# A change to a kernel

A Trainium2 kernel in raw Bass. Each change is traced through the code before it is run; then its result is given, and at the end why.

## The inputs

From the reference program:

~~~python
D_MODEL = 1024
BATCH = 1
SEQ = 256
DEPTH = 2
DEC_BATCH = 8
DEC_SEQ = 4
PAST_LEN = 2048
PAGE_SIZE = 128
N_MIXERS = 2
N_CONV_LAYERS = (DEPTH + N_MIXERS - 1) // N_MIXERS
N_RET_LAYERS = DEPTH // N_MIXERS
CONV_DIM = D_MODEL
CONV_WIDTH = 3
RET_HEADS = 4
RET_DK = D_MODEL // RET_HEADS
RET_DV = 2 * RET_DK
RET_CHUNK = 128
ROPE_BASE = 10000.0
N_MEM = 256
XA_HEADS = 4
XA_DIM = D_MODEL // XA_HEADS
XA_WIDTH = XA_HEADS * XA_DIM
N_GROUPS = 4
EXPERTS_PER_GROUP = 8
N_EXPERTS = N_GROUPS * EXPERTS_PER_GROUP
TOP_K_IN_GROUP = 2
EXPERT_FF = 256
EPS = 1e-6
CONV_MIX_W = 3 * CONV_DIM
CONV_IN = CONV_MIX_W + XA_WIDTH
CONV_OUT_IN = CONV_DIM + XA_WIDTH
RET_MIX_W = 2 * RET_HEADS * RET_DK + 2 * RET_HEADS * RET_DV
RET_IN = RET_MIX_W + XA_WIDTH
RET_OUT_IN = RET_HEADS * RET_DV + XA_WIDTH
kernel_name = 'hybrid_conv_retention_hmoe_step'
_drawn_inputs = setup_inputs
def setup_inputs(seed: int = 0) -> dict:
    key = jax.random.key(seed)
    ks = jax.random.split(key, 24)
    f32 = jnp.float32
    def nrm(k, shape, scale):
        return jax.random.normal(k, shape, f32) * scale
    return {
        'x_prompt': nrm(ks[0], (BATCH, SEQ, D_MODEL), 1.0),
        'x_sample': nrm(ks[1], (DEC_BATCH, DEC_SEQ, D_MODEL), 1.0),
        'state_conv': nrm(ks[2], (N_CONV_LAYERS, DEC_BATCH, CONV_WIDTH - 1, CONV_DIM), 1.0),
        'state_ret': nrm(ks[3], (N_RET_LAYERS, DEC_BATCH, RET_HEADS, RET_DK, RET_DV), 0.25),
        'cache_mem_k': nrm(ks[4], (DEPTH, DEC_BATCH, N_MEM, XA_HEADS, XA_DIM), 1.0),
        'cache_mem_v': nrm(ks[5], (DEPTH, DEC_BATCH, N_MEM, XA_HEADS, XA_DIM), 1.0),
        'mem_prompt': nrm(ks[6], (BATCH, N_MEM, D_MODEL), 1.0),
        'norm_mix': 1.0 + nrm(ks[7], (DEPTH, D_MODEL), 0.02),
        'norm_ffn': 1.0 + nrm(ks[8], (DEPTH, D_MODEL), 0.02),
        'mem_norm': 1.0 + nrm(ks[9], (DEPTH, D_MODEL), 0.02),
        'w_mem_kv': nrm(ks[10], (DEPTH, D_MODEL, 2 * XA_WIDTH), D_MODEL ** -0.5),
        'conv_w_in': nrm(ks[11], (N_CONV_LAYERS, D_MODEL, CONV_IN), D_MODEL ** -0.5),
        'conv_w': nrm(ks[12], (N_CONV_LAYERS, CONV_WIDTH, CONV_DIM), CONV_WIDTH ** -0.5),
        'conv_w_out': nrm(ks[13], (N_CONV_LAYERS, CONV_OUT_IN, D_MODEL), CONV_OUT_IN ** -0.5),
        'ret_w_in': nrm(ks[14], (N_RET_LAYERS, D_MODEL, RET_IN), D_MODEL ** -0.5),
        'ret_gn': 1.0 + nrm(ks[15], (N_RET_LAYERS, RET_HEADS * RET_DV), 0.02),
        'ret_w_out': nrm(ks[16], (N_RET_LAYERS, RET_OUT_IN, D_MODEL), RET_OUT_IN ** -0.5),
        'moe_w_group': nrm(ks[17], (DEPTH, D_MODEL, N_GROUPS), D_MODEL ** -0.5),
        'moe_w_router': nrm(ks[18], (DEPTH, D_MODEL, N_EXPERTS), D_MODEL ** -0.5),
        'moe_w_gate_up': nrm(ks[19], (DEPTH, N_EXPERTS, D_MODEL, 2 * EXPERT_FF), D_MODEL ** -0.5),
        'moe_w_down': nrm(ks[20], (DEPTH, N_EXPERTS, EXPERT_FF, D_MODEL), EXPERT_FF ** -0.5),
        'final_norm': 1.0 + nrm(ks[21], (D_MODEL,), 0.02),
    }
def setup_inputs(seed=0):
    import zlib
    import numpy as np
    out = dict(_drawn_inputs(seed))
    spreads = {}
    factors = {'mem_norm': 2.768, 'ret_gn': 3.099, 'final_norm': 2.752}
    for name, (base, spread) in spreads.items():
        noise = np.random.default_rng([zlib.crc32(name.encode()), seed]).standard_normal(out[name].shape)
        drawn = base * np.exp(spread * noise) if base else spread * noise
        out[name] = __import__('jax').numpy.asarray(drawn.astype(out[name].dtype))
    for name, factor in factors.items():
        out[name] = (out[name] * factor).astype(out[name].dtype)
    return out
~~~

## The kernel

This version passes the check below. Parts that the changes do not touch are left out, as marked.

~~~python
from contextlib import ExitStack
import numpy as np
import concourse.bass as bass
from concourse import mybir
F32 = mybir.dt.float32
I32 = mybir.dt.int32
U32 = mybir.dt.uint32
ALU = mybir.AluOpType
ACT = mybir.ActivationFunctionType
AX = mybir.AxisListType
P = 128
D = 1024
# ... lines 13 to 15 left out
T = TP + TD
# ... lines 17 to 20 left out
FF = 256
NE, NG = 32, 4
EPG = NE // NG
EPS = 1e-6
SLOT = 4096
R = 7
SPILL = 6
FILL = 1
CAP = 32
PASSES = -(-T // CAP)
PK = 4
PACKS = NE // PK
SPILL_PE = {"picked": 1, "turned": 2, "gate_up": 3, "gates_turned": 4, "act_turned": 5, "rows": 6}
SPILL_DVE = {"began": 1, "selected": 2, "gated": 3, "x_out": 7, "xt_out": 9, "gates_out": 10, "silu": 11, "act": 12,
             "actT_out": 13, "rows_out": 15, "added": 23}
STEP_PE, STEP_DVE = 14, 22
FIRST = ((0, 2), (2, 4), (4, 8))
PIECE = (0, 0, 1, 1, 2, 2, 2, 2)
BIG = 3.0e38
BLK = [(0, 128), (128, 128), (256, 32)]
# ... lines 41 to 47 stand in the diff
        out += [("gu", (l, i, c)) for c in range(4)]
        if l == 0 and i in MEMORY_IN:
            out.append(("kv1", MEMORY_IN[i]))
        out += [("dn", (l, i, n)) for n in range(2)]
    return out
HOLD = 3
RIN_BLOCKS = (2, 3, 5, 6, 8, 9, 11, 12)
SEQ_B = ([("rin", 0)]
         + [x for h in range(H) for x in [("rin", 3 * h + c) for c in (1, 2, 3)] + [("st", 2 * h + f) for f in range(2)]]
         + [("rin", 13)]
         + [("kc1", c) for c in range(4)] + [("vc1", c) for c in range(4)] + [("rout", c) for c in range(6)])
SEQ = SEQ_A + pack_sequence(0) + SEQ_B + pack_sequence(1)
EXTRA = {("gu", (0, 1, 1)): 0, ("gu", (0, 1, 2)): 4, ("gu", (1, 1, 1)): 1, ("gu", (1, 1, 2)): 2, ("gu", (1, 1, 3)): 3,
         ("gu", (0, 0, 3)): 5, ("gu", (1, 0, 3)): 6,
         ("dn", (1, 2, 1)): 8, ("gu", (1, 3, 0)): 9, ("dn", (0, 2, 1)): 10,
         ("dn", (0, 2, 0)): 11}
# ... lines 64 to 70 stand in the diff
                                      (("gu", (1, 1, 3)), 0), (("gu", (1, 1, 3)), 1)),
                  ("dn", (1, 1, 0)): ((("gu", (1, 1, 2)), 0), (("gu", (1, 0, 3)), 1)),
                  ("dn", (1, 1, 1)): ((("gu", (1, 0, 3)), 2), (("gu", (1, 0, 3)), 3), (("gu", (1, 0, 3)), 4)),
                  ("gu", (1, 3, 1)): ((("dn", (1, 2, 1)), 0), (("gu", (1, 3, 0)), 0))}
BY_HALVES = {("gu", (0, 1, 3)): 0, ("dn", (1, 1, 0)): 1}
HELD_BEFORE = {("dn", (1, 2, 1)): ("gu", (1, 1, 1)), ("gu", (1, 3, 0)): ("gu", (1, 1, 2)),
               ("dn", (0, 2, 1)): ("gu", (0, 1, 1)), ("dn", (0, 2, 0)): ("gu", (0, 1, 2))}
SPLIT = ("gu", (1, 2, 0))
RING = [name for name in SEQ if name not in EXTRA]
for held in range(HOLD + 1):
    RING.insert(RING.index(("rin", 0)) + 1 + R * held, ("held", held))
AT = {name: n for n, name in enumerate(RING)}
LOADS = {name: sum(1 for m in range(n % R, n + 1, R) if RING[m][0] != "held") for n, name in enumerate(RING)}
SPILL_AT = {("dn", (l, PACKS - 1, 1)): l for l in range(2)}
def constant_columns():
    cols = [("ident", P), ("ones", P), ("tri", P), ("cos", T), ("sin", T),
            ("decay", H * 2 * P), ("dmask", TD), ("inner", H * NS), ("tail", 2 * H), ("kvm", 2 * H), ("fold", P),
            ("neghalf", 3), ("thr", PASSES - 1), ("slots", CAP)]
    at, out = 0, {}
    for n, w in cols:
# ... lines 91 to 103 left out
def build(nc, a):
    with ExitStack() as ctx:
# ... lines 106 to 108 left out
        def S(name):
            if name not in sems:
                sems[name] = ctx.enter_context(nc.semaphore(name))
            return sems[name]
# ... lines 113 to 115 left out
        xT_ = sb("xT", KD * T)
# ... lines 117 to 119 left out
        bank = [ctx.enter_context(nc.psum_tensor(f"bank{i}", [P, 512], F32)) for i in range(8)]
        def C(name, rows=P):
            o, w = CC[name]
            return cst[0:rows, o:o + w]
# ... lines 124 to 126 left out
        def ar(off, n):
            return arena[:, off:off + n]
        def v3(ap, k):
            return ap.rearrange("p (k t) -> p k t", k=k)
        def v4(ap, o, k):
            return ap.rearrange("p (o k n) -> p o k n", o=o, k=k)
        HM1, KTO, VO, SQO, CATO, PHO, QMO = 0, 2048, 4096, 6144, 8448, 15360, 18688
        xT, hT = v3(xT_[:, :], KD), v3(hT_[:, :], KD)
# ... lines 135 to 142 left out
        qx = v3(ar(PHO, 8 * T), 8)
# ... lines 144 to 151 left out
        kept = v3(ar(PHO + 2752, T), 2)
        u_sb = v3(ar(PHO + 2752 + T, T), 2)
# ... lines 154 to 157 left out
        zr = v3(ar(PHO, 4 * T), 4)
        kept_r, u_r, rot2 = v3(ar(PHO + 4 * T, T), 2), v3(ar(PHO + 5 * T, T), 2), ar(PHO + 6 * T, T)
        full = [ar(SQO + 576 + 306 * i, 306) for i in range(2)]
        yc = [ar(SQO + 1188 + 288 * i, T) for i in range(2)]
        stc = v3(ar(PHO + 2304, 128), 8)
        cvp = v3(ar(PHO + 2432, 16), 8)
        cvs = v3(ar(PHO + 2448, 128), 8)
# ... lines 165 to 168 left out
        qTh, kTh = v3(ar(PHO, 576), 2), v3(ar(PHO + 576, 576), 2)
        vtok = v3(ar(PHO + 2304, 1024), 2)
        s1, on = v3(ar(HM1, 1024), 2), v3(ar(HM1 + 1024, 1024), 2)
        ktail, ST = v3(ar(SQO, 512), 2), ar(SQO + 512, 384)
        rot = ar(SQO + 896, 288)
        dec = CATO + 16 * T
        early = v3(ar(CATO + 2048, KD * T), KD)
        cosr, sinr = ar(SQO + 1184, T), ar(SQO + 1472, T)
        vdec, odec, ocr = ar(dec, 512), ar(dec + 512, 512), ar(dec + 1024, 512)
        kvar = [ar(dec + 1536 + 256 * i, 256) for i in range(2)]
        STd = ar(dec + 2048, TD)
        th = [ar(SQO + 1184 + 288 * i, T) for i in range(2)]
        bn6, mv, gv = small[:, 36:48], small[:, 48:52], small[:, 52:56]
        idle = small[0:1, 62:63]
        nrm = ar(PHO + 2752, 576)
        ms, rstd = nrm[:, 0:288], nrm[:, 288:576]
        ro = [PHO]
        def rt(n, dt=F32):
            x = ar(ro[0], n)
            ro[0] += n
# ... lines 189 to 202 stand in the diff
        cmx, cgt, npf = rt(1), rt(PASSES - 1), rt(1)
        rk = v3(rt(3 * NE), 3)
        router = rt(576)
        wr_sb, lpart = router[:, 0:288], router[:, 288:576]
        ms3, rstd3 = rt(3), rt(3)
        npass = small[:, 60:62].bitcast(I32)
        ROUTE = 1728
        assert ro[0] <= PHO + ROUTE and PHO + ROUTE + 3072 <= 20992
        XGO = CATO + 2048 + SLOT
        htok_ = v3(ar(PHO + ROUTE, 2048), 2)
        htok = [htok_[:, b, :] for b in range(2)]
        htok3 = ar(PHO + ROUTE + 2048, 256)
        yo_, xg_ = [ar(CATO + o, 1024) for o in (2048, 4096)], [ar(CATO + o, 1024) for o in (3072, 5120)]
        onehot = ar(SQO, 3 * P).rearrange("p (b c s) -> p b c s", b=3, c=PK)
        gated = ar(SQO + 384, 3 * P).rearrange("p (b c s) -> p b c s", b=3, c=PK)
        onehot_m, gated_m = v3(ar(SQO, 3 * P), 3), v3(ar(SQO + 384, 3 * P), 3)
        act_, tg = ar(SQO + 768, FF), ar(SQO + 1024, FF)
        actT = v3(ar(SQO + 1280, FF), 2)
        GT = ar(SQO + (KD - 1) * T, T)
# ... lines 222 to 229 left out
        def beside(name):
            half, waves = SLOT // 2, CC["cos"][0]
            return {0: (ar(CATO, half), ar(CATO + 4608, 1536), ar(CATO + 4096, 512)),
# ... lines 233 to 236 left out
                    5: (ar(PHO + ROUTE + 2304, 1536), ar(KTO + 1024, 1024), ar(SQO + 768, 1536)),
# ... lines 238 to 243 left out
        def first_half():
            waves = CC["cos"][0]
            return ar(PHO + ROUTE + 2304, 1536), cst[:, waves + 1088:waves + 1600]
# ... lines 247 to 272 left out
        def wait_used(eng, name):
            k, c = name
            if k in ("gu", "dn"):
                l, i, part = c
                eng.wait_ge(S("gu_sum" if k == "gu" else "y_sum"), (4 if k == "gu" else 2) * (PACKS * l + i) + part + 1)
                return
            sem, v = {"kv0": ("kv_sum", 2 * (c + 1)), "kv1": ("kv_sum", 8 + 2 * (c + 1)),
# ... lines 280 to 311 left out
        def out_mixed(i, what, c):
            return OUT_FIRST[i] + OUT_ORDER[i][(what, c)]
        def tile_done(i, o):
            if o >= 4:
                return out_mixed(i, "tile", o)
            return out_mixed(i, "x21" if o < 2 else "x12", OUT_CHUNKS[i] - 2)
        def projected(i, c, p):
            return (0, 7 * 3 + 4, 7 * 3 + 4 + 7 * 5 + 4)[i] + 7 * c + p
        OUT_PRODUCT = {"p7": 1, "p1": 2, "p2": 3, "p6": 4, "p5": 5, "p4": 6, "p3": 7}
        def out_summed(i, what, c):
            return (0, 3 * 3 + 5 * len(RIN_BLOCKS))[i] + 3 * c + {"s3": 1, "s1": 2, "s4": 3}[what]
        def out_kept(i, c):
            return (CIN_KEPT, CIN_KEPT + 3 + 3 * len(RIN_BLOCKS))[i] + c + 1
        def out_quarter(i, c, q):
            return v4(slot(AT[(("cout", "rout")[i], c)] % R)[:, q * quarter:(q + 1) * quarter], 2, 4)
        def out_turned(i, b):
            at = ((CATO + 16 * T, KTO), (SQO, PHO + ROUTE, CATO))[i][b]
            return [v3(ar(at + 2 * T * n, 2 * T), 4) for n in range(4)]
        def out_banks():
            return [v3(bank[b][:, 0:T], 2) for b in (3, 2, 1, 4)]
# ... lines 332 to 338 stand in the diff
            return RIN_FIRST + 4 + 5 * RIN_BLOCKS.index(c) + ("c11", "u3", "c22", "c21", "c12").index(what) + 1
        def rin_kept(what, c):
            return CIN_KEPT + 3 + 3 * RIN_BLOCKS.index(c) + ("p1", "u2", "p5").index(what) + 1
        def rin_summed(what, c):
            return 3 * 3 + 5 * RIN_BLOCKS.index(c) + {"s3": 1, "s2": 3, "s1": 4, "s4": 5}[what]
        def rin_quarter(c, q):
            w = slot(AT[("rin", c)] % R)[:, q * quarter:(q + 1) * quarter]
            return [v3(w[:, 512 * o:512 * o + 512], 4) for o in range(2)]
        def rin_whole(c, q):
            return slot(AT[("rin", c)] % R)[:, q * quarter:(q + 1) * quarter]
        def quad_banks(h):
            return bank[4:8] if h == H - 1 else bank[0:4]
        def block_banks(c):
            return [v3(bank[b][:, 0:T], 2) for b in ((0, 1, 7, 4) if c % 3 == 2 else (0, 1, 2, 3))]
        def cin_quarter(c, q):
            return v4(slot(AT[("cin", c)] % R)[:, q * quarter:(q + 1) * quarter], 2, 4)
        def cin_banks(c):
            return [v3(bank[4 * (c % 2) + n][:, 0:T], 2) for n in range(4)]
        @block.sync
        def _(sp):
# ... lines 359 to 365 left out
            def source(name):
                k, c = name
                if k in ("kv0", "kv1"):
# ... lines 369 to 371 left out
                if k in ("gu", "dn"):
                    l, i, part = c
                    return a[k][((4 if k == "gu" else 2) * (PACKS * l + i)) + part]
                return a[k][c]
            def spill(L):
                sp.wait_ge(S(f"npass{L}"), 1)
                more = sp.value_load(npass[0:1, L:L + 1], min_val=0, max_val=PASSES - 1)
                with sp.If(more > 0):
                    sp.wait_ge(S("y_added"), KD * PACKS * (L + 1))
                    with sp.Fori(0, more) as p:
                        with sp.Fori(0, PACKS) as i:
                            sp.wait_ge(S(f"spill_dve{L}"), p * (STEP_DVE * PACKS) + i * STEP_DVE + SPILL_DVE["began"])
                            for j in range(SPILL):
                                src = a["gu"][bass.ds(i * 4 + (L * 4 * PACKS + j), 1)] if j < 4 else \
                                    a["dn"][bass.ds(i * 2 + (L * 2 * PACKS + j - 4), 1)]
# ... lines 387 to 435 left out
            for name in RING:
                for other, part in PARTS_AHEAD_OF.get(name, ()):
                    load_part(other, part)
                if name == ("gu", (1, 0, 0)):
# ... lines 440 to 470 left out
        def _(pe):
# ... lines 472 to 509 left out
            def attention(i):
# ... lines 511 to 531 left out
                def turn(q):
# ... lines 533 to 537 left out
                    for mb in range(2):
                        mm = pe.transpose(bank[3 + q % 2][:, mb * P:(mb + 1) * P], Pm[q % 2][:, mb * P:(mb + 1) * P],
                                          C("ident"))
# ... lines 541 to 592 left out
                for dt in range(2):
                    mm = pe.transpose(bank[0][:, dt * P:(dt + 1) * P], od[:, dt * P:(dt + 1) * P], C("ident"))
# ... lines 595 to 648 left out
            def partial_logits(i, k):
# ... lines 650 to 653 left out
                pe.matmul(bank[6][0:NG + NE, 0:T], wr[:, k, :], xT[:, k, :], start=(k == 0), stop=(k == KD - 2),
                          skip_group_check=True).then_inc(S("partial"), 1)
            def turn_scaled(i, k):
                if k >= 2:
                    pe.wait_ge(S("htok_out"), KD * i + k - 1)
                for b in range(2):
                    mm = pe.transpose(bank[5 + 2 * (k % 2)][:, b * P:(b + 1) * P], xT[:, k, b * P:(b + 1) * P],
                                      C("ident"))
# ... lines 662 to 665 left out
            def decode_rows(half):
                for g in range(4):
                    mm = pe.matmul(bank[5 + 2 * half][32 * g:32 * g + 32, 2 * P:3 * P], xT[:, 2 * g + half, TP:T],
                                   C("ident"), start=True, stop=True, skip_group_check=True)
                mm.then_inc(S("h_turned"), 1)
            def token_sums(k):
                for b in range(2):
                    pe.matmul(token_bank[:, b:b + 1], sq[:, k, b * P:(b + 1) * P], C("ones")[:, 0:1],
                              start=(k == 0 and b == 0), stop=(k == KD - 1), skip_group_check=True)
                for g in range(4):
                    mm = pe.matmul(token_bank[32 * g:32 * g + 32, 2:3], sq[:, k, TP:T], C("ones")[:, 0:1],
                                   start=False, stop=(k == KD - 1), skip_group_check=True)
                return mm
            def partial_sums(i):
                E = NG + NE
                pe.wait_ge(S("squares_added"), 2 * i + 3)
                pe.wait_ge(S("mixing"), tile_done(i, 4 + TOKEN_TILE))
                token_sums(0)
                pe.wait_ge(S("partial_out"), i + 1)
# ... lines 685 to 700 stand in the diff
                    pe.matmul(bank[3][:, :], C("ident"), xT_[:, 0:512], start=True, stop=True)
                pe.wait_ge(S("htok_out"), KD * (i + 1))
                pe.wait_ge(S("chosen"), 2 * i + 1)
                ranks = v3(bank[5][:, 0:4 * NE], 4)
                pe.matmul(ranks[:, 0:2, :], C("tri"), M[:, 0:2, :], start=True, stop=False, skip_group_check=True)
                pe.matmul(ranks[:, 1:3, :], C("ones"), M[:, 0:1, :].to_broadcast([P, 2, NE]), start=False,
                          stop=False, skip_group_check=True)
                pe.matmul(ranks[:, 2, :], C("ones"), M[:, 1, :], start=False, stop=False, skip_group_check=True)
                for g in range(4):
                    pe.matmul(ranks[32 * g:32 * g + 32, 2, :], C("tri", TD)[:, 0:TD], M[0:TD, 2, :], start=False,
# ... lines 711 to 717 stand in the diff
                                   stop=(bb == 2), skip_group_check=True)
                mm.then_inc(S("counted"), 1)
            def picked_decode():
                for m in range(4):
                    r = slice(32 * m, 32 * m + 32)
                    pe.matmul(bank[X_BANKS[m]][:, 0:256], onehot_m[r, 2, :], htok3[r, :], start=True, stop=False,
                              skip_group_check=True)
            def picked_prompt(m):
                for b in range(2):
                    mm = pe.matmul(bank[X_BANKS[m]][:, 0:256], onehot_m[:, b, :], htok[b][:, m * 256:(m + 1) * 256],
                                   start=False, stop=(b == 1), skip_group_check=True)
                return mm
            def gate_up_landed(L, i, c):
                name = ("gu", (L, i, c))
                if name in EXTRA:
                    pe.wait_ge(*beside_in(name))
                    return blocks(beside(name))
                if name in BY_HALVES:
                    pe.wait_ge(S(f"front_half{L}"), 16)
# ... lines 737 to 740 left out
            def down_landed(L, i, n):
                name = ("dn", (L, i, n))
# ... lines 743 to 773 left out
            def turn_gates():
                for b, (t0, n) in enumerate(BLK):
                    mm = pe.transpose(bank[7][:, t0:t0 + n], gated_m[0:n, b, :], C("ident", n)[:, 0:n])
                return mm
            def turn_act():
                for f in range(2):
                    mm = pe.transpose(bank[3][:, f * P:(f + 1) * P], act_[:, f * P:(f + 1) * P], C("ident"))
                return mm
            def turn_picked(n, src):
                for k in range(4):
                    mm = pe.transpose(bank[n][:, k * P:(k + 1) * P], src[:, (4 * n + k) * P:(4 * n + k + 1) * P],
                                      C("ident"))
                return mm
            def spread(L, o, b):
                return pe.matmul(bank[b][:, 0:T], yo_[L][:, o * P:(o + 1) * P], GT, start=True, stop=True)
            def experts(L):
                def pick(i):
                    pe.wait_ge(S("selected"), PACKS * L + i + 1)
                    if i >= 2:
                        pe.wait_ge(S("y_out_a"), PACKS * L + i - 1)
                        pe.wait_ge(S("y_out_d"), PACKS * L + i - 1)
# ... lines 795 to 805 stand in the diff
                        if o == 0:
                            pe.wait_ge(S("y_out_a"), PACKS * L + i + 1)
                        if o == 0 and i:
                            pe.wait_ge(S("y_added"), KD * PACKS * L + KD * i)
                        if o == 4:
                            pe.wait_ge(S("y_out_d"), PACKS * L + i + 1)
                        if o == 6 and L == 1 and i == PACKS - 1:
                            pe.wait_ge(S("y_out_a"), 2 * PACKS + 1)
                        if o == 1 and i != PACKS - 2:
                            pe.wait_ge(S("actT_out"), PACKS * L + min(i + 2, PACKS))
                        if o >= 3:
                            pe.wait_ge(S("y_added"), KD * PACKS * L + KD * i + o - 2)
                        spread(L, o, SPREAD[i == PACKS - 2][o % 3]).then_inc(S("spread"), 1)
                def last_quarters():
                    i = PACKS - 1
                    pe.wait_ge(S("last_half"), 16)
                    down_quarter(0, slot(AT[RING[-1]] % R)).then_inc(S("y_sum"), 1)
                    down_quarter(1, landed(pe, RING[-1])).then_inc(S("y_sum"), 1)
                    combine(i, (4, 5))
                    pe.wait_ge(S("squares_added"), 6)
                    final_sums((0,), "squared", KD * NORM["final"])
# ... lines 827 to 834 stand in the diff
                        more = pe.value_load(npass[0:1, L:L + 1], min_val=0, max_val=PASSES - 1)
                    if i >= 2:
                        pe.wait_ge(S("y_added"), KD * PACKS * L + KD * (i - 1))
                    for c in range(4):
                        if c < 2:
                            pe.wait_ge(S("xt_out_a"), 4 * (PACKS * L + i) + 2 * c + 2)
                        if c == 2:
                            pe.wait_ge(S("xt_out_d"), PACKS * L + i + 1)
                        if c == 2 and i == PACKS - 1:
                            combine(i - 1, range(0, 5))
# ... lines 845 to 850 stand in the diff
                        pick(i + 1)
                    if i == 0:
                        pe.wait_ge(S(f"npass{L}"), 1)
                    if L == 0 and i in MEMORY_IN:
                        j = 2 * MEMORY_IN[i]
                        if j:
                            pe.wait_ge(S("kv1_out"), j)
                        memory_kv(1, j)
                        memory_kv(1, j + 1)
                    pe.wait_ge(S("gated"), PACKS * L + i + 1)
                    if i:
                        pe.wait_ge(S("gt_out"), PACKS * L + i)
                    turn_gates().then_inc(S("gt_turned"), 1)
                    if L == 0 and i in MEMORY_IN:
                        pe.wait_ge(S("kv1_out"), 2 * MEMORY_IN[i] + 2)
                    pe.wait_ge(S("act_ready"), PACKS * L + i + 1)
                    turn_act().then_inc(S("act_turned"), 1)
                    if i and i < PACKS - 1:
                        combine(i - 1)
                    if i + 1 < PACKS:
                        turn_x(i + 1)
# ... lines 872 to 879 left out
                with pe.If(more > 0):
                    pe.wait_ge(S("y_added"), KD * PACKS * L + KD * PACKS)
                    with pe.Fori(0, more) as p:
                        with pe.Fori(0, PACKS) as i:
                            it = p * PACKS + i
                            pe.wait_ge(S(f"spill_dve{L}"), it * STEP_DVE + SPILL_DVE["selected"])
                            picked_decode()
                            for m in range(4):
                                mm = picked_prompt(m)
                            mm.then_inc(S(f"spill_pe{L}"), 1)
                            pe.wait_ge(S(f"spill_dve{L}"), it * STEP_DVE + SPILL_DVE["x_out"])
                            turn_picked(0, xg_x)
                            turn_picked(1, xg_x).then_inc(S(f"spill_pe{L}"), 1)
# ... lines 893 to 1081 left out
            def keys_and_scores(h):
# ... lines 1083 to 1085 left out
                for c in range(2):
                    for dt in range(2):
                        mm = pe.transpose(bank[7][:, (2 * c + dt) * P:(2 * c + dt + 1) * P],
                                          kTh[:, dt, c * P:(c + 1) * P], C("ident"))
# ... lines 1090 to 1105 left out
                for dt in range(2):
                    for j in range(4):
                        mm = pe.matmul(bank[5][32 * j:32 * j + 32, dt * P:(dt + 1) * P], kTh[:, dt, dec_t],
                                       C("ident"), start=True, stop=True, skip_group_check=True)
# ... lines 1110 to 1143 left out
            def turn_outputs(h):
                for c in range(2):
                    pe.wait_ge(S("r_normed"), 2 * h + c + 1)
                    for e in range(4):
                        mm = pe.transpose(bank[5 + c][:, e * P:(e + 1) * P], on[:, c, e * P:(e + 1) * P], C("ident"))
# ... lines 1149 to 1162 left out
            def last_drained(c, o):
# ... lines 1164 to 1166 left out
                if o == 2:
                    pe.wait_ge(S("r_normed"), 9)
                    pe.wait_ge(S("d_state"), 16 * H)
                    for e in range(4):
                        mm = pe.transpose(bank[7][:, e * P:(e + 1) * P], on[:, 0, e * P:(e + 1) * P], C("ident"))
# ... lines 1172 to 1181 left out
        def _(act):
# ... lines 1183 to 1202 left out
            def keep_out(i):
                top, side, third, fifth = out_banks()
                for c in range(OUT_CHUNKS[i] - 1):
# ... lines 1206 to 1208 left out
                    act.activation(out_u[i], top, ACT.Copy).then_inc(S("kept"), 1)
            def residual_squares(i):
                keep_out(i)
                for k in range(KD):
                    if k:
                        rows_out(i, k - 1)
                    if k == KD - 1:
                        act.wait_ge(S("partial"), (KD - 1) * (i + 1))
                        act.activation(lpart[0:NG + NE, :], bank[6][0:NG + NE, 0:T], ACT.Copy) \
# ... lines 1218 to 1284 left out
            def route(i):
# ... lines 1286 to 1294 left out
                for b in range(3):
                    act.activation(g4[:, b, :], lg4[:, b, :], ACT.Exp, bias=ng[:, b:b + 1],
                                   scale=rstd3[:, b:b + 1], accum_out=gs[:, b:b + 1]).then_inc(S("gate_exps"), 1)
                act.wait_ge(S("gate_maxima"), 2 * i + 2)
                for b in range(3):
                    act.activation(e8[:, b, :], em8[:, b, :], ACT.Exp, bias=ne[:, b:b + 1],
                                   scale=rstd3[:, b:b + 1], accum_out=es[:, b:b + 1]).then_inc(S("gate_exps"), 1)
            def experts(L):
                xg, yo = xg_[L], yo_[L]
                def picked_out(i):
                    for m in (0, 2):
                        act.wait_ge(S("x_picked"), 4 * PACKS * L + 4 * i + m + 1)
                        act.activation(xg[:, m * 256:(m + 1) * 256], bank[X_BANKS[m]][:, 0:256], ACT.Copy) \
                           .then_inc(S("xg_out_a"), 1)
                def turned_out(i):
                    act.wait_ge(S("xg_turned"), 2 * PACKS * L + 2 * i + 1)
                    for k in range(4):
                        act.activation(xgT[:, k, :], bank[0][:, k * P:(k + 1) * P], ACT.Copy,
                                       scale=G(f"ffn{L}")[:, k:k + 1]).then_inc(S("xt_out_a"), 1)
                picked_out(0)
                turned_out(0)
                for i in range(PACKS):
# ... lines 1317 to 1321 left out
                    if i + 1 < PACKS:
                        picked_out(i + 1)
                    if L == 0 and i in MEMORY_IN:
                        memory_ahead(2 * MEMORY_IN[i], 2 * MEMORY_IN[i] + 1)
# ... lines 1326 to 1329 left out
                    if i + 1 < PACKS:
                        turned_out(i + 1)
# ... lines 1332 to 1435 left out
        def _(dve):
# ... lines 1437 to 1535 left out
            def residual(i):
                V_(dve.memset(lg4, 0.0))
                top, side, third, fifth = out_banks()
                for c in range(OUT_CHUNKS[i] - 1):
# ... lines 1540 to 1557 left out
                    dve.tensor_tensor(out_u[i], out_u[i], third, ALU.add).then_inc(S("mixing"), 1)
                    dve.wait_ge(S("mixing"), out_mixed(i, "w", c))
                    dve.tensor_tensor(both, both, out_u[i].unsqueeze(2).to_broadcast([P, 2, 2, half_t]), ALU.add) \
# ... lines 1561 to 1584 left out
            def route(i):
                dve.wait_ge(S("logits"), i + 1)
                V_(dve.tensor_reduce(gmax, rlg, AX.X, ALU.max))
                V_(dve.tensor_tensor(pen, rlg, gmax.unsqueeze(2).to_broadcast([P, 3, NG]), ALU.is_equal))
                V_(dve.scalar_tensor_tensor(out=pen, in0=C("slots")[:, 0:NG].unsqueeze(1).to_broadcast([P, 3, NG]),
                                            scalar=-float(NE + 1), in1=pen, op0=ALU.add, op1=ALU.mult))
                V_(dve.tensor_reduce(gf, pen, AX.X, ALU.min))
                V_(dve.tensor_tensor(pen, pen, gf.unsqueeze(2).to_broadcast([P, 3, NG]), ALU.not_equal))
                V_(dve.scalar_tensor_tensor(out=lem, in0=pen.unsqueeze(3).to_broadcast([P, 3, NG, EPG]), scalar=-BIG,
                                            in1=rle.rearrange("p b (g e) -> p b g e", g=NG),
                                            op0=ALU.mult, op1=ALU.add))
                lemf = lem.rearrange("p b g e -> p b (g e)")
                for b in range(3):
                    dve.max(em8[:, b, :], lemf[:, b, :]).then_inc(S("top"), 1)
                for b in range(3):
                    dve.wait_ge(S("top"), 3 * i + b + 1)
                    ins = dve.max_index(ei8[:, b, :], em8[:, b, :], lemf[:, b, :])
                V_(ins)
                V_(dve.tensor_scalar(ef, ei8[:, :, 0:2], 1.0, None, ALU.add))
                V_(dve.tensor_tensor(oh, C("slots").unsqueeze(1).unsqueeze(1).to_broadcast([P, 3, 2, NE]),
                                     ef.unsqueeze(3).to_broadcast([P, 3, 2, NE]), ALU.is_equal))
                dve.tensor_tensor(M, oh[:, :, 0, :], oh[:, :, 1, :], ALU.add).then_inc(S("chosen"), 1)
                dve.tensor_copy(lg4[:, 0:2, :], rlg[:, 0:2, :])
                dve.tensor_copy(lg4[0:TD, 2, :], rlg[0:TD, 2, :]).then_inc(S("chosen"), 1)
                dve.wait_ge(S("chosen"), 2 * i + 1)
                dve.wait_ge(S("ranks"), i + 1)
                ranks = v3(bank[5][:, 0:4 * NE], 4)
                dve.scalar_tensor_tensor(out=rk[:, 0:2, :], in0=ranks[:, 0:2, :], scalar=1.0, in1=M[:, 0:2, :],
                                         op0=ALU.add, op1=ALU.mult)
                V_(dve.tensor_copy(M[:, 2, :], ranks[:, 3, :]))
                V_(dve.scalar_tensor_tensor(out=rk[:, 2, :], in0=ranks[:, 2, :], scalar=1.0, in1=M[:, 2, :],
                                            op0=ALU.add, op1=ALU.mult))
            def gates_known(i):
                dve.wait_ge(S("rstd_tok"), i + 1)
                dve.scalar_tensor_tensor(out=ng, in0=gmax, scalar=-1.0, in1=rstd3, op0=ALU.mult, op1=ALU.mult) \
                   .then_inc(S("gate_maxima"), 1)
                dve.scalar_tensor_tensor(out=ne, in0=em8[:, :, 0], scalar=-1.0, in1=rstd3, op0=ALU.mult, op1=ALU.mult) \
                   .then_inc(S("gate_maxima"), 1)
                dve.wait_ge(S("gate_exps"), 6 * i + 6)
                V_(dve.reciprocal(es, es))
                V_(dve.tensor_tensor(pe2, e8[:, :, 0:2], es.unsqueeze(2).to_broadcast([P, 3, 2]), ALU.mult))
                V_(dve.tensor_tensor(fr, pe2[:, :, 0], pe2[:, :, 1], ALU.add))
                V_(dve.tensor_tensor(fr, fr, gs, ALU.mult))
                V_(dve.reciprocal(fr, fr))
                V_(dve.tensor_scalar(fr, fr, 0.5, None, ALU.mult))
                V_(dve.tensor_tensor(pe2, pe2, fr.unsqueeze(2).to_broadcast([P, 3, 2]), ALU.mult))
                for k in range(2):
                    V_(dve.tensor_tensor(prod[:, :, k, :], oh[:, :, k, :],
                                         pe2[:, :, k].unsqueeze(2).to_broadcast([P, 3, NE]), ALU.mult))
                V_(dve.tensor_tensor(Gm, prod[:, :, 0, :], prod[:, :, 1, :], ALU.add))
            def passes_known(i):
                dve.wait_ge(S("counted"), i + 1)
                V_(dve.tensor_reduce(cmx[0:1, :], bank[4][0:1, 0:NE], AX.X, ALU.max))
                V_(dve.tensor_scalar(cgt[0:1, :], C("thr")[0:1, :], cmx[0:1, 0:1], None, ALU.is_lt))
                V_(dve.tensor_reduce(npf[0:1, :], cgt[0:1, :], AX.X, ALU.add))
                dve.tensor_copy(npass[0:1, i:i + 1], npf[0:1, :]).then_inc(S(f"npass{i}"), 1)
            def chosen_slots(e):
                return dve.tensor_tensor(onehot, C("slots").unsqueeze(1).unsqueeze(1).to_broadcast([P, 3, PK, CAP]),
                                         rk[:, :, bass.ds(e, PK)].unsqueeze(3).to_broadcast([P, 3, PK, CAP]),
                                         ALU.is_equal)
            def slot_gates(e):
# ... lines 1646 to 1652 left out
                return dve.tensor_tensor(xT[:, o, :], xT[:, o, :], bank[b][:, 0:T], ALU.add)
            def gained_rows(L, n, dst):
                g = G(f"ffn{L}")[:, 4 * n:4 * n + 4].unsqueeze(2).to_broadcast([P, 4, P])
                return dve.tensor_tensor(dst[:, 4 * n:4 * n + 4, :], v3(bank[n][:, :], 4), g, ALU.mult)
            def experts(L):
                xg, yo = xg_[L], yo_[L]
                def select(i):
                    chosen_slots(PK * i).then_inc(S("selected"), 1)
                def gates(i):
                    dve.wait_ge(S("selected"), PACKS * L + i + 1)
                    slot_gates(PK * i).then_inc(S("gated"), 1)
                def picked_out(i):
                    for m in (1, 3):
                        dve.wait_ge(S("x_picked"), 4 * PACKS * L + 4 * i + m + 1)
                        dve.tensor_copy(xg[:, m * 256:(m + 1) * 256], bank[X_BANKS[m]][:, 0:256]).then_inc(S("xg_out_d"), 1)
                def turned_out(i):
                    dve.wait_ge(S("xg_turned"), 2 * PACKS * L + 2 * i + 2)
                    gained_rows(L, 1, xgT).then_inc(S("xt_out_d"), 1)
                def add_pack(i, part=range(KD)):
                    for o in part:
# ... lines 1673 to 1682 stand in the diff
                for i in range(PACKS):
                    if i == PACKS - 1:
                        dve.wait_ge(S(f"npass{L}"), 1)
                        more = dve.value_load(npass[0:1, L:L + 1], min_val=0, max_val=PASSES - 1)
                    if i == PACKS - 1:
                        add_pack(i - 1)
                    dve.wait_ge(S("tanh"), PACKS * L + i + 1)
                    silu_up(lambda ins: V_(ins)).then_inc(S("act_ready"), 1)
                    if i + 1 < PACKS:
                        picked_out(i + 1)
                    dve.wait_ge(S("act_turned"), PACKS * L + i + 1)
                    dve.tensor_copy(actT, v3(bank[3][:, 0:FF], 2)).then_inc(S("actT_out"), 1)
                    if i and i < PACKS - 1:
                        add_pack(i - 1)
                    if i + 1 < PACKS:
                        turned_out(i + 1)
                        dve.wait_ge(S("gt_turned"), PACKS * L + i + 1)
                        gates(i + 1)
                    if i + 2 < PACKS:
                        dve.wait_ge(S("gated"), PACKS * L + i + 2)
# ... lines 1703 to 1718 left out
                with dve.If(more > 0):
                    dve.wait_ge(S("y_added"), KD * PACKS * L + KD * PACKS)
                    dve.memset(cmx[0:1, :], 0.0).then_inc(S(f"spill_dve{L}"), 1)
                    with dve.Fori(0, more) as p:
                        dve.tensor_scalar(rk, rk, -float(CAP), None, ALU.add).then_inc(S(f"spill_shift{L}"), 1)
                        with dve.Fori(0, PACKS) as i:
# ... lines 1725 to 1727 left out
                            dve.wait_ge(S(f"spill_dve{L}"), it * STEP_DVE + SPILL_DVE["selected"])
# ... lines 1729 to 2017 left out
        def _(pool):
# ... lines 2019 to 2036 left out
            def route(i):
# ... lines 2038 to 2041 left out
                for c in range(OUT_CHUNKS[i] - 1):
                    other_sums(i, c)
                    if c == 0:
                        pool.wait_ge(S("router_in"), 16 * (i + 1))
                        pool.tensor_tensor(v3(wr_sb, KD), v3(wr_sb, KD),
                                           G(f"ffn{i}").unsqueeze(2).to_broadcast([P, KD, NG + NE]), ALU.mult) \
# ... lines 2048 to 2127 left out
def constants():
# ... lines 2129 to 2134 left out
    put("ident", np.eye(P))
# ... lines 2136 to 2163 left out
def lay_out(x):
# ... lines 2165 to 2199 left out
    o["wr"] = np.ascontiguousarray(w.reshape(2, KD, P, NG + NE).transpose(0, 2, 1, 3).reshape(2, P, KD * 36))
    o["gu"] = np.ascontiguousarray(x["moe_w_gate_up"].reshape(2, PACKS, PK, 4, 2, P, 2 * FF)
# ... lines 2202 to 2205 left out
    o["dn"] = w.reshape(4 * PACKS, P, SLOT)
# ... lines 2207 to 2230 left out
~~~

## The check

Each version is built for the chip and then run in the instruction-level simulator with its race detector on. The run must end, and the outputs must be finite and agree with the reference within bounds. A version can fail by a data race, a semaphore race, a deadlock, NaN or inf, wrong values, a read of memory that it has not written, or a refusal by the build. The simulator fills memory that was never written with NaN and refuses most reads of bytes that still belong to an earlier tile.

## Change 1, to the kernel above

~~~diff
--- before.py
+++ after.py
@@ -41,7 +41,7 @@
 LOGG = [float(np.log1p(-np.exp2(-5.0 - h))) for h in range(H)]
 SEQ_A = ([("kv0", c) for c in range(4)] + [("cin", c) for c in range(8)] + [("kc0", c) for c in range(4)]
          + [("vc0", c) for c in range(4)] + [("cout", c) for c in range(4)])
-MEMORY_IN = {1: 0, 2: 1, 4: 2, 5: 3}
+MEMORY_IN = {2: 0, 4: 1, 5: 2, 6: 3}
 def pack_sequence(l):
     out = []
     for i in range(PACKS):
@@ -64,7 +64,7 @@
 PARTS_AHEAD_OF = {("dn", (0, 0, 0)): ((("gu", (0, 1, 2)), 0), (("gu", (0, 0, 3)), 0)),
                   ("gu", (0, 1, 0)): ((("gu", (0, 1, 1)), 0), (("gu", (0, 1, 1)), 1)),
                   ("gu", (0, 1, 3)): ((("gu", (0, 0, 3)), 1), (("gu", (0, 1, 2)), 1)),
-                  ("kv1", 0): ((("gu", (0, 0, 3)), 2), (("gu", (0, 1, 1)), 2)),
+                  ("dn", (0, 1, 0)): ((("gu", (0, 0, 3)), 2), (("gu", (0, 1, 1)), 2)),
                   ("gu", (0, 3, 0)): ((("dn", (0, 2, 1)), 0), (("dn", (0, 2, 1)), 1),
                                       (("dn", (0, 2, 0)), 0), (("dn", (0, 2, 0)), 1)),
                   ("gu", (1, 0, 0)): ((("gu", (1, 1, 1)), 0), (("gu", (1, 1, 1)), 1), (("gu", (1, 0, 3)), 0),
@@ -189,14 +189,15 @@
             return x if dt == F32 else x.bitcast(dt)
         rlx = v3(bank[0][:, 0:120], 3)
         rlg, rle = rlx[:, :, 0:NG], rlx[:, :, NG:NG + NE]
+        lem = rt(96).rearrange("p (b g e) -> p b g e", b=3, g=NG)
+        pen, ef, gf = v3(rt(12), 3), v3(rt(6), 3), rt(3)
+        ro[0] = PHO + 256
         em8, e8 = (v3(rt(24), 3) for _ in range(2))
         ei8 = v3(rt(24, U32), 3)
         g4, lg4 = v3(rt(12), 3), v3(rt(12), 3)
-        gmax, gf, ng, ne, gs, es, fr = (rt(3) for _ in range(7))
-        pen = v3(rt(12), 3)
-        lem = rt(96).rearrange("p (b g e) -> p b g e", b=3, g=NG)
-        ef, pe2, idxf = (v3(rt(6), 3) for _ in range(3))
-        assert ro[0] == PHO + 243
+        gmax, ng, ne, gs, es, fr = (rt(3) for _ in range(6))
+        pe2 = v3(rt(6), 3)
+        assert ro[0] == PHO + 376
         oh = rt(192).rearrange("p (b k e) -> p b k e", b=3, k=2)
         prod = rt(192).rearrange("p (b k e) -> p b k e", b=3, k=2)
         M, Gm = v3(rt(96), 3), v3(rt(96), 3)
@@ -332,7 +333,7 @@
         LAST_BANKS = (1, 4, 2, 3)
         TOKEN_TILE = 0
         token_bank = bank[LAST_BANKS[TOKEN_TILE]]
-        out_u = (v3(ar(PHO + 2752 + T, T), 2), v3(ar(PHO + 243, T), 2))
+        out_u = (v3(ar(PHO + 2752 + T, T), 2), v3(ar(PHO + 376, T), 2))
         def rin_count(c, p):
             return sum(7 if d in RIN_BLOCKS else 4 for d in range(c)) + p
         def rin_mixed(what, c):
@@ -685,16 +686,21 @@
                 for b, (t0, n) in enumerate(BLK):
                     pe.matmul(bank[0][0:n, 40 * b:40 * b + E], lpart[0:E, t0:t0 + n], C("ident", E)[:, 0:E],
                               start=(b == 0), stop=False, skip_group_check=True)
+            def fill(out, n):
+                pe.matmul(out[:, 0:n], C("ident"), xT_[:, 0:n], start=True, stop=True)
             def last_sums(i):
                 E, k = NG + NE, KD - 1
                 wr = v3(wr_sb, KD)
+                fill(bank[4], 384)
                 pe.wait_ge(S("mixing"), tile_done(i, k))
                 for b, (t0, n) in enumerate(BLK):
                     mm = pe.matmul(bank[0][0:n, 40 * b:40 * b + E], xT[:, k, t0:t0 + n], wr[:, k, :],
                                    start=False, stop=True, skip_group_check=True)
                 mm.then_inc(S("logits"), 1)
+                fill(bank[4], 128)
                 pe.wait_ge(S("squared"), KD * NORM[f"ffn{i}"] + KD)
                 token_sums(k).then_inc(S("ffn_sums"), 1)
+                fill(bank[4], 128)
                 turn_scaled(i, k)
             def route(i):
                 for _ in range(FILL):
@@ -711,7 +717,8 @@
                               stop=True, skip_group_check=True)
                 pe.matmul(ranks[:, 3, :], C("fold", TD), M[0:TD, 2, :], start=False, stop=True,
                           skip_group_check=True).then_inc(S("ranks"), 1)
-                pe.matmul(bank[3][:, :], C("ident"), xT_[:, 0:512], start=True, stop=True)
+                for _ in range(2):
+                    fill(bank[3], 448)
             def count_chosen():
                 for bb, (t0, n) in enumerate(BLK):
                     mm = pe.matmul(bank[4][:, 0:NE], C("ones", n), M[0:n, bb, :], start=(bb == 0),
@@ -795,11 +802,20 @@
                     picked_decode()
                     for m in range(4):
                         picked_prompt(m).then_inc(S("x_picked"), 1)
+                def turn_half(i, n):
+                    pe.wait_ge(S("xg_out_a"), 2 * PACKS * L + 2 * i + n + 1)
+                    pe.wait_ge(S("xg_out_d"), 2 * PACKS * L + 2 * i + n + 1)
+                    turn_picked(n, xg_[L]).then_inc(S("xg_turned"), 1)
                 def turn_x(i):
                     for n in range(2):
-                        pe.wait_ge(S("xg_out_a"), 2 * PACKS * L + 2 * i + n + 1)
-                        pe.wait_ge(S("xg_out_d"), 2 * PACKS * L + 2 * i + n + 1)
-                        turn_picked(n, xg_[L]).then_inc(S("xg_turned"), 1)
+                        turn_half(i, n)
+                def first_rows():
+                    pe.wait_ge(S("selected"), PACKS * L + 1)
+                    picked_decode()
+                    for m in range(3):
+                        picked_prompt(m).then_inc(S("x_picked"), 1)
+                    turn_half(0, 0)
+                    picked_prompt(3).then_inc(S("x_picked"), 1)
                 def combine(i, part=range(KD)):
                     pe.wait_ge(S("gt_out"), PACKS * L + i + 1)
                     for o in part:
@@ -827,8 +843,7 @@
                     combine(i, (6, 7))
                     final_sums(range(4, KD), "squared", KD * NORM["final"]).then_inc(S("final_sum"), 1)
                 pe.wait_ge(S("htok_scaled"), 3 * (L + 1))
-                pick(0)
-                turn_x(0)
+                first_rows()
                 for i in range(PACKS):
                     if i == PACKS - 1:
                         pe.wait_ge(S(f"npass{L}"), 1)
@@ -845,6 +860,8 @@
                         if c == 3 and i == PACKS - 1:
                             combine(i - 1, range(5, KD))
                         gate_up_chunk(c, gate_up_landed(L, i, c), xgT).then_inc(S("gu_sum"), 1)
+                        if i == 0 and c == 0:
+                            turn_half(0, 1)
                     if i == 0:
                         count_chosen()
                     if i + 1 < PACKS:
@@ -1673,10 +1690,10 @@
                         dve.wait_ge(S("spread"), KD * PACKS * L + KD * i + o + 1)
                         add_rows(o, SPREAD[i == PACKS - 2][o % 3]).then_inc(S("y_added"), 1)
                 select(0)
+                picked_out(0)
+                turned_out(0)
                 gates_known(L)
                 gates(0)
-                picked_out(0)
-                turned_out(0)
                 dve.wait_ge(S("gated"), PACKS * L + 1)
                 select(1)
                 passes_known(L)
~~~

### Trace

1. The hunks, in the order of the diff.
 - `MEMORY_IN` moves the four `kv1` loads from packs 1, 2, 4, 5 to packs 2, 4, 5, 6.
 - The `PARTS_AHEAD_OF` key `("kv1", 0)` becomes `("dn", (0, 1, 0))`.
 - The `rt` block is laid out again: `lem`, `pen`, `ef`, `gf` first, then a jump to `PHO + 256`. `idxf` is gone.
 - `out_u[1]` moves from `PHO+243` to `PHO+376`.
 - `fill` is added, with three fills of `bank[4]` in `last_sums`.
 - The 512-column fill of `bank[3]` behind the ranks in `route` becomes two of 448.
 - PE gains `turn_half` and `first_rows`. The second half of pack 0's turn goes behind gate-up chunk 0.
 - DVE runs `picked_out(0)` and `turned_out(0)` before `gates_known(L)` and `gates(0)`.

2. `MEMORY_IN`. Values stay 0..3 in rising order, so PE's `j = 2 * MEMORY_IN[i]` runs 0, 2, 4, 6, at packs 2, 4, 5, 6. The wait on `kv1_out` of j and the later wait of `2 * MEMORY_IN[i] + 2` give 2, 4, 6, 8, as before. `RING`, `AT` and `LOADS` are derived from `SEQ`, so the slots follow. The banks and destinations of `memory_kv` are in left-out lines, so whether pack 6 suits them is not settled here.

3. `PARTS_AHEAD_OF`. Before, pack 1 read gu(0,1,0..3), kv1 0, dn(0,1,0), so the parts went ahead of kv1 0. Now pack 1 has no `kv1`, and dn(0,1,0) follows gu(0,1,3) directly. The parts keep their place in the issue order.

4. The `rt` layout. `lem` 96, `pen` 12, `ef` 6, `gf` 3 take 0..117. From 256: `em8`, `e8`, `ei8` 72, `g4`, `lg4` 24, six of 3 give 18, `pe2` 6, so 256+120 = 376, which the assertion states. Then `oh` ends at 568, `prod` 760, `M`/`Gm` 952, `cmx`/`cgt`/`npf` 962 (PASSES is 9), `rk` 1058, `router` 1634, `ms3`/`rstd3` 1640. The limit `ROUTE` is 1728, so it fits.

5. Does the shift of 133 columns put an early writer on live data? `wr_sb` goes from 925..1213 to 1058..1346. In `qx` both ranges lie in planes 3 and 4 (864..1440), and both touch `kTh` (576..1152) and `kept_r` (1152..1440). `out_u[1]` now covers 376..664 and so reaches `qx` plane 2 and the first 88 columns of `kTh`, which the old place did not. The wait before its first write is in left-out lines of `keep_out`, so this stays a possible point only.

6. `fill(bank[4], 384)` stands before `tile_done(i, k)`. `LAST_BANKS` gives bank 4 to tile 5. Does DVE still read it? `partial_sums` waits `partial_out >= i+1`, which ACT posts only after `partial >= (KD-1)*(i+1)`. Those seven increments include the product that reads `xT[:, 5, :]`, the tile that DVE adds from bank 4. The exact wait in `partial_logits` is left out, but that operand needs tile 5 finished. The fill's own inputs are `ident` and `xT_[:, 0:384]`, tiles 0 and 1, already read by PE. Later fills and `count_chosen` write bank 4 on the same engine, and the Trainium skill on PSUM says matmul writes land in issue order. The shorter fills of `bank[3]` stay within the columns of the old one. Nothing fails here.

7. PE at the start of `experts(0)`. `first_rows` waits `selected >= 1`, picks m = 0, 1, 2 (`x_picked` 3), then `turn_half(0, 0)` waits `xg_out_a >= 1` and `xg_out_d >= 1`. Then comes m = 3. `turn_half(0, 1)`, which brings `xg_turned` to 2, comes after gate-up chunk 0, and that chunk waits `xt_out_a >= 2`.

8. DVE now: `select(0)`; `picked_out(0)` waits `x_picked` 2 and 4; `turned_out(0)` waits `xg_turned >= 2`; only then `gates_known(0)`, the sole printed poster of `gate_maxima` (two increments).

9. ACT is not in the diff. Its `route(i)` has `act.wait_ge(S("gate_maxima"), 2 * i + 2)` before the `e8` exps. Its `experts` begins with `picked_out(0)`, which posts `xg_out_a`, then `turned_out(0)`, which posts `xt_out_a`. The call sites are left out. Can the exps come after `turned_out(0)` on ACT's queue?

10. The passing code answers this. There DVE ran `gates_known`, with its wait `gate_exps >= 6*i + 6`, before `picked_out(0)`. ACT's `turned_out(0)` waits `xg_turned >= 1`, which PE posts only after `xg_out_d >= 1`, which DVE posts in `picked_out(0)`. Had the exps stood behind ACT's `turned_out(0)`, that version would have waited for ever, yet it passes. So all six exps are ahead of ACT's `turned_out(0)`, and the Trainium skill on PSUM says the ScalarE and VectorE queues are strict FIFO.

11. The new waits, for L = 0.
 - ACT is held at `gate_maxima >= 2`, value 0, so `turned_out(0)` does not run and `xt_out_a` stays 0.
 - PE is held at the latest at chunk 0, `xt_out_a >= 2`. If `picked_out(0)` is also behind the exps, it is held already at `xg_out_a >= 1`.
 - `turn_half(0, 1)` is therefore never issued, and `xg_turned` never reaches 2.
 - DVE is held in `turned_out(0)` at `xg_turned >= 2`, with `gates_known(0)` behind it.
 - `gate_maxima` stays 0, which closes the cycle ACT → DVE → PE → ACT.

12. Could an earlier value break it? L = 0 is the first use of `gate_maxima` and `xt_out_a`, so nothing has been counted. Weight arrival does not matter, since the cycle holds with every load landed.

13. Weighing. The layout and the bank 4 fills close on what is printed. The new reach of `out_u[1]` and memory work in pack 6 are only possible faults, and `out_u[1]` comes into use only in layer 1. The cycle is certain on every schedule, in layer 0's first pack. The forecast is a hang: DVE waits for a turned half that PE issues only after ACT, which waits for DVE's gate maxima.

Verdict before the run: it deadlocks (chance of passing: 4 in 100).

### Result

The version deadlocked.

~~~text
DeadlockException: Deadlock detected!
simulate(): machine quiescent with 17 timeline(s) still parked — deadlock:
  core 0 I-147: parked on SemWait { wait: SyncWait { sync_type: semaphore, id: 131, ant_name: Some("gu_sum"), wait_mode: sem_ge_imm, wait_value: Some(1), wait_reg: None }, receive_overhead_ns: 0 }
  core 0 I-1832: parked on SemWait { wait: SyncWait { sync_type: semaphore, id: 187, ant_name: Some("xg_out_a"), wait_mode: sem_ge_imm, wait_value: Some(1), wait_reg: None }, receive_overhead_ns: 12 }
  core 0 I-6190: parked on SemWait { wait: SyncWait { sync_type: semaphore, id: 236, ant_name: Some("gate_maxima"), wait_mode: sem_ge_imm, wait_value: Some(1), wait_reg: None }, receive_overhead_ns: 4 }
  core 0 I-7623: parked on SemWait { wait: SyncWait { sync_type: semaphore, id: 186, ant_name: Some("x_picked"), wait_mode: sem_ge_imm, wait_value: Some(4), wait_reg: None }, receive_overhead_ns: 7 }
[cut]
~~~

## Trying a fix

Step 11 found the cycle. ACT is parked at `gate_maxima` 1, already ahead of its `picked_out(0)`; PE therefore waits at `xg_out_a` 1, and DVE at `x_picked` 4, with `gates_known` behind. The repair must post the maxima first; splitting that function leaves the gate arithmetic late.

~~~diff
--- before.py
+++ after.py
@@ -1632,5 +1632,5 @@
                 V_(dve.scalar_tensor_tensor(out=rk[:, 2, :], in0=ranks[:, 2, :], scalar=1.0, in1=M[:, 2, :],
                                             op0=ALU.add, op1=ALU.mult))
-            def gates_known(i):
+            def maxima_known(i):
                 dve.wait_ge(S("rstd_tok"), i + 1)
                 dve.scalar_tensor_tensor(out=ng, in0=gmax, scalar=-1.0, in1=rstd3, op0=ALU.mult, op1=ALU.mult) \
@@ -1638,4 +1638,5 @@
                 dve.scalar_tensor_tensor(out=ne, in0=em8[:, :, 0], scalar=-1.0, in1=rstd3, op0=ALU.mult, op1=ALU.mult) \
                    .then_inc(S("gate_maxima"), 1)
+            def gates_known(i):
                 dve.wait_ge(S("gate_exps"), 6 * i + 6)
                 V_(dve.reciprocal(es, es))
@@ -1691,4 +1692,5 @@
                         add_rows(o, SPREAD[i == PACKS - 2][o % 3]).then_inc(S("y_added"), 1)
                 select(0)
+                maxima_known(L)
                 picked_out(0)
                 turned_out(0)
~~~

Both maxima are posted before DVE waits for rows. ACT can finish the exps and copy rows, PE can pick block 3, run chunk 0 and turn the second half, and DVE then reaches `gates_known`. All counts stay the same. The risks are ones the hang hid: the moved `out_u[1]` and `lg4`, `memory_kv` in pack 6, and a left-out load wait before chunk 0. A pass is somewhat more likely than not. Chance of passing: 72 in 100.

The patched version passed the check.

The patched version passed, so the cycle is gone. That run does not prove each kept hunk alone, and the patched version was not run on a chip. The patch cures the fault, since DVE now posts both maxima before its wait for the fourth pick. It orders slightly more than the cycle needs: the copy of m = 1 could have stayed ahead of the maxima, as the hung run had already passed its wait. It gives up a little of the change: DVE's first row copies again stand behind the `rstd_tok` wait and the two maxima. The gate arithmetic stays behind the turned rows.

## Why change 1 failed

The deciding rule comes from the code: each queue runs in order, and a cycle closes when every parked wait needs a post that is queued behind another parked wait. The Trainium skill on debugging hangs names unsatisfiable semaphore waits as a cause, so a chip would hang too (not run). Before the change, DVE called `gates_known(L)` ahead of `picked_out(0)`, so the maxima were posted before any wait on picked rows.

The trace in hindsight. The trace's forecast of a hang was right. Steps 8 and 10 decided it: `gate_maxima` is posted behind DVE's pick waits, and the passing order proves that ACT's exps precede its `turned_out(0)`.

False steps: 11, "ACT is held at `gate_maxima >= 2`": the parked wait is >= 1, and it stands in left-out lines. 11, "DVE is held in `turned_out(0)` at `xg_turned >= 2`": it is held earlier, in `picked_out(0)`, at `x_picked` >= 4 with three posted. 13, "DVE waits for a turned half": it waits for the fourth pick.

Step 11's conditional, PE at `xg_out_a >= 1`, is what happened. Steps 2 and 5 rested on left-out lines. The patched version keeps both the pack 6 load and the moved `out_u[1]`, so both pass in the simulator.

To carry over. When work on one in-order engine is moved ahead of a block that posts a semaphore, list each post now delayed and follow its waiter through the other queues to see whether the moved work's own waits depend on it.
